# A change to a kernel

A Trainium2 kernel in raw Bass. Each change is traced through the code before it is run; then its result is given, and at the end why.

## The inputs

From the reference program:

~~~python
D_MODEL = 1024
BATCH = 1
SEQ = 256
DEPTH = 2
HEAD_DIM = 64
EPS = 1e-6
N_BRANCH = 3
CONV_WIDTH = D_MODEL
CONV_KERNEL = 31
RET_HEADS = 4
RET_QK_DIM = D_MODEL // RET_HEADS
RET_V_DIM = 2 * RET_QK_DIM
RET_CHUNK = 128
RET_THETA = 10000.0
ATTN_HEADS = D_MODEL // HEAD_DIM
ATTN_KV_HEADS = 4
ATTN_WINDOW = 128
ATTN_BLOCK = 128
ROPE_THETA = 500000.0
ROPE_DIM = HEAD_DIM // 4
IN_SPLITS = (
    2 * CONV_WIDTH,
    CONV_WIDTH,
    RET_HEADS * RET_QK_DIM,
    RET_HEADS * RET_QK_DIM,
    RET_HEADS * RET_V_DIM,
    RET_HEADS * RET_V_DIM,
    ATTN_HEADS * HEAD_DIM,
    ATTN_KV_HEADS * HEAD_DIM,
    ATTN_KV_HEADS * HEAD_DIM,
    ATTN_HEADS * HEAD_DIM,
    N_BRANCH * D_MODEL,
)
IN_WIDTH = sum(IN_SPLITS)
D_MIX = D_MODEL
N_Q_HEADS = 8
N_KV_HEADS = 2
GQA_GROUP = N_Q_HEADS // N_KV_HEADS
D_ATTN = N_Q_HEADS * HEAD_DIM
D_KV = N_KV_HEADS * HEAD_DIM
WINDOW = 128
ATT_BLOCK = 128
N_BUCKETS = 32
MAX_DISTANCE = 128
D_CONV = D_MIX // 4
CONV_WIDTH_2 = 3
def setup_inputs(seed=0):
    out = dict(first_inputs(seed))
    for name, value in second_inputs(seed + 1).items():
        if name != "x":
            out[name + "_2"] = value
    return out
def setup_inputs(seed=0):
    import zlib
    import numpy as np
    out = dict(_drawn_inputs(seed))
    spreads = {}
    factors = {'conv_b': 4.766,
     'conv_ln_g': 7.603,
     'conv_ln_b': 8.0,
     'q_norm_g': 8.0,
     'k_norm_g': 8.0,
     'attn_sink': 8.0,
     'norm1_g_2': 6.029,
     'norm2_g_2': 8.0,
     'q_norm_g_2': 8.0,
     'k_norm_g_2': 8.0,
     'attn_sink_2': 22.073,
     'sgu_b_2': 8.0,
     'out_norm_g_2': 6.944}
    for name, (base, spread) in spreads.items():
        noise = np.random.default_rng([zlib.crc32(name.encode()), seed]).standard_normal(out[name].shape)
        drawn = base * np.exp(spread * noise) if base else spread * noise
        out[name] = __import__('jax').numpy.asarray(drawn.astype(out[name].dtype))
    for name, factor in factors.items():
        out[name] = (out[name] * factor).astype(out[name].dtype)
    return out
~~~

## The kernel

This version passes the check below. Parts that the changes do not touch are left out, as marked.

~~~python
import numpy as np
from contextlib import ExitStack
import concourse.bass as bass
from concourse import mybir
F32 = mybir.dt.float32
F32R = mybir.dt.float32r
U32 = mybir.dt.uint32
ACT = mybir.ActivationFunctionType
ALU = mybir.AluOpType
AX = mybir.AxisListType
P = 128
DEPTH = 2
D = 1024
KT = D // P
T = 256
# ... lines 16 to 20 left out
CH = 512
# ... lines 22 to 132 left out
        self.engine, self.sem, self.n = engine, sem, 0
# ... lines 134 to 177 left out
def first_layer(nc, env, l, inp):
# ... lines 179 to 184 left out
    h_hi, h_lo = env["h_hi"], env["h_lo"]
# ... lines 186 to 233 left out
    with ExitStack() as cx:
        psA = cx.enter_context(nc.psum_tensor("f_psA" + tag, [P, 4, CH], F32))
        psS = cx.enter_context(nc.psum_tensor("f_psS" + tag, [P, 4, CH], F32))
        names = """diag_ready acc_read small_ready small_read
# ... lines 238 to 241 left out
        S = {n: cx.enter_context(nc.semaphore("f_" + n + tag)) for n in names}
# ... lines 243 to 250 left out
        for name, count in (("norm", 4), ("tq0", 2), ("tq1", 2), ("tk", 2)):
            small[name] = m
            m += count
        m_attention = m
        small_after = {}
        for name, count in (("attn_act", 4), ("rs0", 1), ("rs1", 1), ("ro0", 2), ("ro1", 2), ("rs2", 1), ("ro2", 2), ("rs3", 1), ("ro3", 2),
                            ("conv", 2)):
            small_after[name] = m
            m += count
# ... lines 260 to 263 left out
        with nc.Block() as block:
            @block.sync
            def _(sp):
# ... lines 267 to 280 left out
                        sp.wait_ge(S["ada_done"], HALF_MOD)
                        sp.dma_start(Xr[:, :, :], x_dram if l else inp["x"]).then_inc(G["in_x"], 16)
                        if l == 0:
                            sp.wait_ge(S["conv_u"], 1)
                            sp.dma_start(PA[:, :], inp["par1"][1, :, :]).then_inc(G["in_pa"], 16)
                        else:
                            sp.wait_ge(S["r_og"], 8)
                            sp.dma_start(env["par2"], inp["par2"][0, :, :]).then_inc(G["in_pa"], 16)
                    sp.wait_ge(G["unit_done"], g0 + u + 1 - NRAW)
                    env["load"](sp, g0 + u)
                if l == 0:
                    sp.wait_ge(S["x_done"], 4)
                    sp.dma_start(x_dram, Xr[:, :, :]).then_inc(G["x_out"], 16)
            @block.tensor
            def _(pe):
                def small_bank(i):
                    if i >= 4:
                        pe.wait_ge(S["small_read"], i - 3)
                    return psS[:, i % 4, :]
                def transposes(first, src, banks=range(4)):
                    for b in banks:
                        bank = small_bank(first + b)
                        for kk in range(2):
                            for t in range(NT):
                                c = 2 * b + kk
                                last = nc.tensor.transpose(bank[:, kk * T + t * P:kk * T + (t + 1) * P],
                                                           src[:, t, c * P:(c + 1) * P], ident[:, :])
# ... lines 308 to 313 stand in the diff
                    for kk in range(2):
                        for t in range(NT):
                            c = 2 * b + kk
                            last = nc.tensor.matmul(bank[:, kk * T + t * P:kk * T + (t + 1) * P], Xr[:, t, c * P:(c + 1) * P], rt[:, t, :],
                                                    start=True, stop=True)
                    last.then_inc(S["small_ready"], 1)
                for s in steps:
                    name, kind, j, n = s["name"], s["kind"], s["j"], s["n"]
                    if s["ns"] and n + s["ns"] > 4 and kind != "T":
                        pe.wait_ge(S["acc_read"], n + s["ns"] - 4)
                    if kind == "B":
                        u = s["u"]
                        pe.wait_ge(G["lo_ready"], g0 + u + 1)
                        wh, wl = w_hi[:, (g0 + u) % NW, :], w_lo[:, (g0 + u) % NRAW, :]
                        if name == "out0":
                            pe.wait_ge(S["act_lo"], 1)
                        elif name == "out2":
                            pe.wait_ge(S["small_read"], small["attn_act"] + 4)
                        elif name == "out1a":
                            pe.wait_ge(S["small_read"], small["ro1"] + 2)
                        elif name == "out1b":
                            pe.wait_ge(S["small_read"], small["ro3"] + 2)
                        xh, xl = (a_hi, a_lo) if name in ("out0", "out1a", "out1b", "out2") else (h_hi, h_lo)
                        for f in range(2):
                            for kt in range(KT):
                                if u == 0 and f == 0 and kt % 2 == 0:
                                    pe.wait_ge(S["small_read"], small["norm"] + kt // 2 + 1)
# ... lines 341 to 345 left out
                    elif kind == "A":
                        for v in range(s["nu"]):
# ... lines 348 to 352 left out
                            for t in range(NT):
                                for k in range(4):
                                    kt = (4 * v + k) % KT
                                    ts_ = slice(t * P, (t + 1) * P)
                                    for i, (x, w) in enumerate(fp32_pieces(h_hi, h_lo, wh, wl)):
# ... lines 358 to 362 left out
                    elif name == "tq":
                        for b in range(2):
                            bank = small_bank(small[f"tq{j}"] + b)
                            pe.wait_ge(S["a_qn"], NT * (j + 1))
                            for kk in range(2):
                                for t in range(NT):
                                    c = 2 * b + kk
                                    last = nc.tensor.transpose(bank[:, kk * T + t * P:kk * T + (t + 1) * P],
                                                               qn[:, t, j, c * P:(c + 1) * P], ident[:, :])
                            last.then_inc(S["small_ready"], 1)
                    elif name == "tk":
                        for b in range(2):
                            bank = small_bank(small["tk"] + b)
                            pe.wait_ge(S["a_qn"], NT * 3)
                            for kk in range(2):
                                for t in range(NT):
                                    c = 2 * b + kk
                                    last = nc.tensor.transpose(bank[:, kk * T + t * P:kk * T + (t + 1) * P],
                                                               kd[:, t, c * P:(c + 1) * P], ident[:, :])
                            last.then_inc(S["small_ready"], 1)
                    elif name in ("conv_mean", "conv_var"):
                        i = int(name == "conv_var")
                        pe.wait_ge(S["ones_ready"], 1)
                        bank = small_bank(small["conv"] + i)
                        pe.wait_ge(S[("conv_y", "conv_sq")[i]], 1)
                        for kt in range(KT):
                            last = nc.tensor.matmul(bank[:, 0:T], ones[:, :], (cy, tmpx8)[i][:, kt, :], start=kt == 0, stop=kt == KT - 1)
                        last.then_inc(S["small_ready"], 1)
                    elif name == "attn_start":
                        def scores(p):
                            if p:
                                pe.wait_ge(S["s_masked"], p)
                            for hh in range(2):
                                r = slice(64 * hh, 64 * hh + 64)
                                for t in range(NT):
                                    last = nc.tensor.matmul(psS[:, hh, t * T:(t + 1) * T], qT[r, p, t * P:(t + 1) * P],
                                                            kT[r, p // 2, :], start=True, stop=True)
                            last.then_inc(S["s_ready"], 1)
                        pe.wait_ge(S["small_read"], m_attention)
                        scores(0)
                    elif name == "attn_probs":
# ... lines 404 to 408 left out
                        for hh in range(2):
                            for t in range(NT):
                                for jt in range(2):
                                    c = (t * 2 + jt) * P
                                    last = nc.tensor.transpose(psS[:, 2 + hh, c:c + P],
# ... lines 414 to 427 left out
                        pe.wait_ge(S["s_masked"], 8)
                        pe.wait_ge(S["acc_read"], by[("attn_values", 7)]["n"] + 1)
                        transposes(small["attn_act"], ag)
                    elif name == "ret_scores":
                        bank = small_bank(small[f"rs{j}"])
                        pe.wait_ge(S["acc_read"], by[("rk", j)]["n"] + 1)
                        q, k_ = (x[:, 2 * (j % 2):2 * (j % 2) + 2, :] for x in (rqT, rkT))
                        for jt in range(2):
                            for k in range(2):
                                last = nc.tensor.matmul(bank[:, jt * T:(jt + 1) * T], k_[:, k, jt * P:(jt + 1) * P],
                                                        q[:, k, :], start=k == 0, stop=k == 1)
                        last.then_inc(S["small_ready"], 1)
                    elif name == "ret_values":
                        pe.wait_ge(S["acc_read"], max(n - 2, by[("rv", j)]["n"] + 2))
                        pe.wait_ge(S["small_read"], small[f"rs{j}"] + 1)
                        for t in range(NT):
                            for jt in range(2):
                                last = nc.tensor.matmul(psA[:, (n + t) % 4, :], dec[:, j % 2, jt * T + t * P:jt * T + (t + 1) * P],
                                                        rv[:, j % 2, jt, :], start=jt == 0, stop=jt == 1)
                        last.then_inc(S["ro_ready"], 1)
                    elif name == "ret_out":
                        for b in range(2):
                            bank = small_bank(small[f"ro{j}"] + b)
                            pe.wait_ge(S["r_og"], 2 * j + 2)
                            for kk in range(2):
                                for t in range(NT):
                                    c = 2 * b + kk
# ... lines 455 to 460 stand in the diff
                    tanh_of.append((s["name"], s["n"], s["n"] + 1 if s["name"] == "cgate" else s["n"] + 2))
                elif s["name"] in ("agate", "rgate"):
                    tanh_of += [(s["name"], s["n"] + t, s["n"] + t + 1) for t in range(NT)]
            tanh_at = {n: q for q, (_, n, _) in enumerate(tanh_of)}
            @block.scalar
            def _(act):
                converted = env["heads"]
                def heads(upto):
                    while converted[0] <= g0 + min(upto, U1 + 1):
                        g = converted[0]
                        act.wait_ge(raw_in[g % NRAW], 16 * (g // NRAW + 1))
                        if g >= NW:
                            act.wait_ge(G["unit_done"], g - NW + 1)
                        nc.scalar.activation(w_hi[:, g % NW, :], raw[:, g % NRAW, :], ACT.Copy).then_inc(G["hi_ready"], 1)
                        converted[0] += 1
                def half_tanh(n):
                    q = tanh_at[n]
                    if q >= 4:
                        act.wait_ge(S["acc_read"], tanh_of[q - 4][2])
                    nc.scalar.activation(tmp[:, q % 4, :], psA[:, n % 4, :], ACT.Tanh, scale=0.5).then_inc(S["tanh_ready"], 1)
                def cast_heads(first, dst, banks):
                    for b in range(banks):
                        act.wait_ge(S["small_ready"], first + b + 1)
                        nc.scalar.activation(dst[:, 2 * b:2 * b + 2, :], psS[:, (first + b) % 4, :].rearrange("p (a n) -> p a n", a=2),
                                             ACT.Copy, scale=0.5).then_inc(S["act_hi"], 1)
                heads(0)
                act.wait_ge(G["in_pa"], 16 * (l + 1))
                for kt in range(KT):
                    act.wait_ge(S["small_ready"], small["norm"] + kt // 2 + 1)
                    nc.scalar.activation(h_hi[:, kt, :], psS[:, (small["norm"] + kt // 2) % 4, (kt % 2) * T:(kt % 2 + 1) * T],
# ... lines 491 to 493 left out
                for s in steps:
# ... lines 495 to 521 left out
                    elif name == "out0":
                        act.wait_ge(S["m_sum"], j + 1)
                        act.wait_ge(G["unit_done"], done("g0", 3))
                        nc.scalar.activation(h_hi[:, 2 * j:2 * j + 2, :], mf[:, 2 * j:2 * j + 2, :], ACT.Copy, scale=0.5).then_inc(S["m_hi"], 1)
# ... lines 526 to 530 left out
                    elif name == "conv_centre":
                        act.wait_ge(S["small_read"], small["conv"] + 1)
                        nc.scalar.activation(tmpx8, cy[:, :, :], ACT.Square).then_inc(S["conv_sq"], 1)
                    elif name == "conv_scale":
                        act.wait_ge(S["small_read"], small["conv"] + 2)
# ... lines 536 to 542 left out
                    elif name in ("tq", "tk"):
                        m = small[f"tq{j}" if name == "tq" else "tk"]
                        dst = qT if name == "tq" else kT
                        for b in range(2):
                            act.wait_ge(S["small_read"], m + b)
                            act.wait_ge(S["small_ready"], m + b + 1)
                            k = (4 * j if name == "tq" else 0) + 2 * b
                            nc.scalar.activation(dst[:, k:k + 2, :].rearrange("p a n -> p (a n)"), psS[:, (m + b) % 4, :], ACT.Copy).then_inc(S["small_read"], 1)
# ... lines 551 to 569 left out
                    elif name == "attn_probs":
# ... lines 571 to 575 left out
                        for hh in range(2):
                            nc.scalar.activation(pt[:, hh, :], psS[:, 2 + hh, :], ACT.Copy).then_inc(S["pt_read"], 1)
# ... lines 578 to 592 left out
            def _(pool):
# ... lines 594 to 612 left out
            def _(dve):
# ... lines 614 to 632 left out
                def cast_rests(first, dst_hi, dst_lo, banks):
                    for b in range(banks):
                        casts[0] += 1
                        dve.wait_ge(S["act_hi"], casts[0])
                        V.scalar_tensor_tensor(dst_lo[:, 2 * b:2 * b + 2, :].rearrange("p a n -> p (a n)"), psS[:, (first + b) % 4, :], 0.5,
                                               dst_hi[:, 2 * b:2 * b + 2, :].rearrange("p a n -> p (a n)").bitcast(F32),
                                               ALU.mult, ALU.subtract).then_inc(S["small_read"], 1)
# ... lines 640 to 645 left out
                for kt in range(KT):
                    dve.wait_ge(S["h_hi_ready"], kt - kt % 2 + 2)
                    ins = V.scalar_tensor_tensor(h_lo[:, kt, :], psS[:, (small["norm"] + kt // 2) % 4, (kt % 2) * T:(kt % 2 + 1) * T],
                                                 par["norm_g"][:, kt:kt + 1], h_hi[:, kt, :].bitcast(F32), ALU.mult, ALU.subtract)
                    ins.then_inc(S["small_read"], 1) if kt % 2 else own.step(ins)
# ... lines 651 to 694 left out
                for s in steps:
# ... lines 696 to 758 left out
                    elif name in ("out0", "out1a", "out1b", "out2"):
# ... lines 760 to 772 left out
                        if name == "out0":
                            dve.wait_ge(S["m_hi"], j + 1)
                            V.scalar_tensor_tensor(h_lo[:, 2 * j:2 * j + 2, :].rearrange("p a n -> p (a n)"), m, 0.5,
                                                   h_hi[:, 2 * j:2 * j + 2, :].rearrange("p a n -> p (a n)").bitcast(F32),
# ... lines 777 to 779 left out
                    elif name == "conv_centre":
                        dve.wait_ge(S["conv_y"], 1)
                        m = small["conv"]
                        dve.wait_ge(S["small_read"], m)
                        dve.wait_ge(S["small_ready"], m + 1)
                        V.tensor_tensor(cy[:, :, :], cy[:, :, :], bc8(psS[:, m % 4, 0:T]), ALU.subtract).then_inc(S["small_read"], 1)
                    elif name == "conv_scale":
                        m = small["conv"]
                        dve.wait_ge(S["small_ready"], m + 2)
                        V.tensor_scalar(rtw, psS[:, (m + 1) % 4, 0:T], EPS, None, ALU.add).then_inc(S["small_read"], 1)
# ... lines 790 to 806 left out
                    elif name == "attn_start":
                        def masked(p):
# ... lines 809 to 812 left out
                            V.tensor_tensor(sm[:, p % 2, :].rearrange("p (a n) -> p a n", a=2), psS[:, 0:2, :], mask, ALU.add).then_inc(S["s_masked"], 1)
# ... lines 814 to 847 left out
                    elif name == "ret_scores":
# ... lines 849 to 851 left out
                        V.scalar_tensor_tensor(dec[:, j % 2, :], psS[:, m % 4, :], 1.0 / 16, dec[:, j % 2, :],
                                               ALU.mult, ALU.mult).then_inc(S["small_read"], 1)
# ... lines 854 to 856 left out
                        for t in range(NT):
                            b = 12 * j + 6 * t
                            own.step(V.bn_stats(BST[:, b:b + 6], o[t]))
                        own.wait()
                        for t in range(NT):
                            b = 12 * j + 6 * t
                            ins = V.bn_aggr(MV[:, 4 * j + 2 * t:4 * j + 2 * t + 2], BST[:, b:b + 6])
                            ins.then_inc(S["r_var"], 1) if t else own.step(ins)
                        if j < 2:
                            decay_arg(j + 2)
                        dve.wait_ge(S["r_rstd"], j + 1)
                        for t in range(NT):
                            V.tensor_scalar(rog[:, t, :], o[t], MV[:, 4 * j + 2 * t:4 * j + 2 * t + 1], RRS[:, 2 * j + t:2 * j + t + 1],
                                            ALU.subtract, ALU.mult).then_inc(S["acc_read"], 1)
                        dve.wait_ge(S["acc_read"], n + 2)
                        for t in range(NT):
                            V.tensor_tensor(rog[:, t, :], rog[:, t, :], rg[:, j % 2, t, :], ALU.mult).then_inc(S["r_og"], 1)
                    elif name == "ret_out":
                        k = 4 * (j % 2)
                        cast_rests(small[f"ro{j}"], a_hi[:, k:k + 4, :], a_lo[:, k:k + 4, :], 2)
                    elif name == "final":
                        dve.wait_ge(G["in_x"], 16 * (l + 2))
                        for t in range(NT):
                            x = Xr[:, t, j * CH:(j + 1) * CH]
                            V.tensor_tensor(x, A[t], x, ALU.add).then_inc(S["x_done"], 1)
                    if s["nu"] and u_tap0 <= s["u"] < u_tap1:
# ... lines 883 to 888 stand in the diff
def clear_sems(nc, S):
    nums = sorted(s.num for s in S.values())
    first = 0
    for i in range(1, len(nums) + 1):
        if i == len(nums) or nums[i] != nums[i - 1] + 1:
            nc.gpsimd.sem_clear(range(nums[first], nums[i - 1] + 1))
            first = i
def persistent(nc, env, cx, inp):
    pb = arena(nc, (nc.sbuf_base + 31) // 32 * 32)
    env["h_hi"] = pb("k_hhi", [P, KT, T], F32R)
    env["h_lo"] = pb("k_hlo", [P, KT, T], F32R)
    env["ident"] = pb("k_ident", [P, P])
    env["mods"] = [pb("k_mod0", [P, 48]), pb("k_mod1", [P, 48])]
    env["xss"] = pb("k_xss", [P, 2 * NT])
    env["rstd"] = pb("k_rstd", [P, NT])
    env["gain2"] = pb("k_gain2", [P, KT])
    env["mhalf"] = pb("k_mhalf", [P, NT])
    env["X_at"] = pb.at[0]
    env["X"] = pb("k_x", [P, NT, D])
    env["base"] = pb.at[0]
    env["const1"] = pb("k_const1", [P, COFF["iota"][0] - COFF["cosr"][0]])
    env["par1"] = pb("k_par1", [P, P1N])
    env["base1"] = pb.at[0]
    env["peer_at"] = env["X_at"] + 11264 + 3840 + 12288
    q = arena(nc, env["peer_at"])
    env["peer_ring"] = q("q_raw", [P, RING, D]), q("q_hi", [P, RING, D], F32R), q("q_lo", [P, RING, D], F32R)
# ... lines 915 to 1002 left out
def prepare(nc, env, inp):
# ... lines 1004 to 1016 left out
    with ExitStack() as cx:
        psb = cx.enter_context(nc.psum_tensor("p_psb", [P, CH], F32))
        names = "in_c in_rel c_tanh_ready c_sum c_ready neg_row half_set bias_mm bias_rows".split()
        S = {n: cx.enter_context(nc.semaphore("p_" + n)) for n in names}
        with nc.Block() as block:
            @block.sync
            def _(sp):
# ... lines 1024 to 1036 left out
            def _(act):
# ... lines 1038 to 1047 left out
            def _(pool):
# ... lines 1049 to 1054 left out
            def _(pe):
# ... lines 1056 to 1059 left out
            def _(dve):
# ... lines 1061 to 1069 left out
def second_mixer(nc, env, l, inp):
    x_dram, G, Q, g0 = env["xd"], env["G"], env["Q"], DEPTH * U1 + l * U2
# ... lines 1072 to 1076 left out
    h_hi, h_lo = env["h_hi"], env["h_lo"]
# ... lines 1078 to 1118 left out
    with ExitStack() as cx:
        psA = cx.enter_context(nc.psum_tensor("s_psA" + str(l), [P, 4, CH], F32))
        psS = cx.enter_context(nc.psum_tensor("s_psS" + str(l), [P, 4, CH], F32))
        names = """in_caus in_bias g1_ready g1_read diag_ready acc_read small_ready small_read
# ... lines 1123 to 1126 left out
        S = {n: cx.enter_context(nc.semaphore("s_" + n + str(l))) for n in names}
# ... lines 1128 to 1130 left out
        for name, count in (("norm", 4), ("tq", 2), ("tk", 1), ("ts", 1), ("ta", 2)):
            small[name] = m
            m += count
        n_out = [by[("outb", c)]["n"] for c in range(2)]
        with nc.Block() as block:
            @block.sync
            def _(sp):
                n1 = COFF["iota"][0]
                sp.dma_start(caus[:, :], inp["consts"][:, n1 + P:n1 + 2 * P]).then_inc(S["in_caus"], 16)
                sp.dma_start(sgw[:, :, :].rearrange("p g t -> p (g t)"), inp["sgw"][l, :, :]).then_inc(S["in_bias"], 16)
                rows = env["bias_rows"]
                sp.wait_ge(G["bias_out"], 16)
                sp.dma_start(bt[:, :, :], bass.AP(rows.tensor, P - 1, [[H2 * BIAS_N - 1, P], [BIAS_N, H2], [1, T]])).then_inc(S["in_bias"], 16)
                for u in range(NRAW, U2):
                    sp.wait_ge(G["unit_done"], g0 + u + 1 - NRAW)
                    env["load"](sp, g0 + u)
                sp.wait_ge(S["small_read"], small["ta"] + 2)
                for i in range(RING):
                    sp.dma_start(q_raw[:, i, :], inp["down"][l * ND + i, :, :]).then_inc(Q["raw" + str(i)], 16)
                sp.wait_ge(S["x_done"], 4)
                sp.dma_start(x_dram, Xr[:, :, :]).then_inc(G["x_out"], 16)
            @block.tensor
            def _(pe):
                def small_bank(i):
                    if i >= 4:
                        pe.wait_ge(S["small_read"], i - 3)
                    return psS[:, i % 4, :]
                def two_tiles(m, tile, ready=None):
                    bank = small_bank(m)
                    for kk in range(2):
# ... lines 1161 to 1166 stand in the diff
                    bank = small_bank(small["norm"] + b)
                    for kk in range(2):
                        for t in range(NT):
                            c = 2 * b + kk
                            last = nc.tensor.matmul(bank[:, kk * T + t * P:kk * T + (t + 1) * P], Xr[:, t, c * P:(c + 1) * P], diag[:, t, :],
                                                    start=True, stop=True)
                    last.then_inc(S["small_ready"], 1)
                for s in steps:
                    name, kind, j, n = s["name"], s["kind"], s["j"], s["n"]
                    if s["ns"] and n + s["ns"] > 4 and kind != "T":
                        pe.wait_ge(S["acc_read"], n + s["ns"] - 4)
                    if kind in "BC":
                        u = s["u"]
                        pe.wait_ge(G["lo_ready"], g0 + u + 1)
                        wh, wl = w_hi[:, (g0 + u) % NW, :], w_lo[:, (g0 + u) % NRAW, :]
                        for f in range(2):
                            for kt in range(KT):
                                c = kt * 256
                                if kind == "B":
                                    ops = [(w[:, c + f * P:c + (f + 1) * P], x[:, kt, :]) for w, x in fp32_pieces(wh, wl, h_hi, h_lo)]
                                else:
                                    ops = [(x[:, kt, f * P:(f + 1) * P], w[:, c:c + 256]) for x, w in fp32_pieces(h_hi, h_lo, wh, wl)]
                                for i, (a, b) in enumerate(ops):
                                    last = nc.tensor.matmul(psA[:, n % 4, f * T:(f + 1) * T], a, b,
                                                            start=kt == 0 and i == 0, stop=kt == KT - 1 and i == 2)
                        last.then_inc(G["unit_done"], 1)
                    elif kind == "A":
                        for v in range(2):
# ... lines 1195 to 1197 left out
                            for t in range(NT):
                                for k in range(4):
# ... lines 1200 to 1202 left out
                                    for i, (x, w) in enumerate(fp32_pieces(h_hi, h_lo, wh, wl)):
# ... lines 1204 to 1206 left out
                        if name == "kvsu":
                            pe.wait_ge(S["small_read"], small["norm"] + 4)
                            for c in range(KT):
                                last = nc.tensor.matmul(psS[:, 2 + c // 4, (c % 4) * P:(c % 4 + 1) * P], G1[:, c:c + 1].to_broadcast([P, P]),
# ... lines 1211 to 1213 left out
                    elif kind == "H":
                        u, first = s["u"], name == "outb"
                        if first:
                            pe.wait_ge(S["small_read"], small["ts"] + 1)
                            pe.wait_ge(S["c_n"], 2)
                        else:
                            pe.wait_ge(S["small_read"], small["ta"] + 2)
# ... lines 1221 to 1237 left out
                    elif name == "scores":
                        pe.wait_ge(S["small_read"], small["tk"] + 1)
                        if j:
                            pe.wait_ge(S["s_masked"], 2 * j)
                        for hh in range(2):
                            r = slice(64 * hh, 64 * hh + 64)
                            nc.tensor.matmul(psS[:, hh, 0:P], qT[r, j, 0:P], kT[r, j // 2, 0:P], start=True, stop=True)
                            last = nc.tensor.matmul(psS[:, hh, P:P + T], qT[r, j, P:T], kT[r, j // 2, :], start=True, stop=True)
                        last.then_inc(S["s_ready"], 1)
                    elif name == "probs":
# ... lines 1248 to 1251 left out
                        for hh in range(2):
                            for c in range(3):
                                last = nc.tensor.transpose(psS[:, 2 + hh, c * P:(c + 1) * P], sm[:, j % 2, hh * 384 + c * P:hh * 384 + (c + 1) * P], ident[:, :])
# ... lines 1255 to 1259 left out
                        for hh in range(2):
                            nc.tensor.matmul(psA[:, n % 4, hh * 64:hh * 64 + 64], pt[:, hh, 0:P], av[:, 0, v], start=True, stop=True)
                            for jt in range(2):
                                last = nc.tensor.matmul(psA[:, n % 4, 128 + hh * 64:128 + hh * 64 + 64], pt[:, hh, (1 + jt) * P:(2 + jt) * P],
                                                        av[:, jt, v], start=jt == 0, stop=jt == 1)
                        last.then_inc(S["o_ready"], 1)
                    elif name == "sgu":
                        pe.wait_ge(S["acc_read"], n - 3)
                        pe.wait_ge(S["g_vn"], 1)
                        pe.wait_ge(S["w_masked"], 1)
                        for t in range(NT):
                            for g in range(4):
                                last = nc.tensor.matmul(psA[:, n % 4, t * 256 + g * 64:t * 256 + (g + 1) * 64], sgw[:, g, :],
                                                        sv[:, t, g * 64:(g + 1) * 64], start=True, stop=True)
                        last.then_inc(S["g_mm"], 1)
                    elif name == "conv_mean":
                        pe.wait_ge(S["acc_read"], n - 3)
                        pe.wait_ge(S["c_sq"], 1)
                        for k in range(2):
                            last = nc.tensor.matmul(psA[:, n % 4, 0:T], ones[:, :], ch[:, k, :], start=k == 0, stop=k == 1)
                        last.then_inc(S["c_mm"], 1)
                    elif name == "sgu_t":
                        pe.wait_ge(S["pt_read"], 8)
                        pe.wait_ge(S["y_n"], 2)
                        two_tiles(small["ts"], lambda kk, t: ys[:, t, kk * P:(kk + 1) * P])
                    elif name == "attn_t":
                        pe.wait_ge(S["s_masked"], 8)
# ... lines 1287 to 1292 stand in the diff
                def heads(upto):
                    while converted[0] <= g0 + min(upto, U2 - 1):
                        g = converted[0]
                        act.wait_ge(raw_in[g % NRAW], 16 * (g // NRAW + 1))
                        act.wait_ge(G["unit_done"], g - NW + 1)
                        nc.scalar.activation(w_hi[:, g % NW, :], raw[:, g % NRAW, :], ACT.Copy).then_inc(G["hi_ready"], 1)
                        converted[0] += 1
                act.wait_ge(S["mod_here"], 1)
                for kt in range(KT):
                    act.wait_ge(S["small_ready"], small["norm"] + kt // 2 + 1)
                    ins = nc.scalar.activation(hv[:, kt, :], psS[:, (small["norm"] + kt // 2) % 4, (kt % 2) * T:(kt % 2 + 1) * T], ACT.Identity,
                                               scale=GS1[:, kt:kt + 1], bias=SH1[:, kt:kt + 1])
                    ins.then_inc(S["small_read" if kt % 2 else "hv_ready"], 1)
                for name, j in ACT2:
                    s = by.get((name, j))
                    n = s["n"] if s else None
                    if (name, j) in HI2:
                        heads(HI2[name, j])
                    if name in ("q", "kvsu"):
                        act.wait_ge(G["unit_done"], g0 + s["u"] + s["nu"])
                        w = CH if name == "q" else P
                        for t in range(NT):
                            i = (0 if name == "q" else 2) + t
                            nc.scalar.activation(tmp[:, i, 0:w], psA[:, (n + t) % 4, 0:w], ACT.Square).then_inc(S["a_sq"], 1)
                    elif name == "sv":
                        act.wait_ge(S["acc_read"], n + 1)
                        nc.scalar.activation(tmp[:, 0, :], sv[:, :, :].rearrange("p t n -> p (t n)"), ACT.Square).then_inc(S["g_sq"], 1)
                    elif name == "g1":
                        for b in range(2):
                            act.wait_ge(S["g1_ready"], b + 1)
                            nc.scalar.activation(g1[:, b * CH:(b + 1) * CH], psS[:, 2 + b, :], ACT.Copy).then_inc(S["g1_read"], 1)
# ... lines 1324 to 1335 left out
                    elif name == "probs":
# ... lines 1337 to 1339 left out
                        for hh in range(2):
                            nc.scalar.activation(pt[:, hh, :], psS[:, 2 + hh, 0:384], ACT.Copy).then_inc(S["pt_read"], 1)
# ... lines 1342 to 1359 left out
                    elif name == "sgu_t":
                        act.wait_ge(S["small_ready"], small["ts"] + 1)
                        for kk in range(2):
                            nc.scalar.activation(a_hi[:, 6 + kk, :], psS[:, small["ts"] % 4, kk * T:(kk + 1) * T], ACT.Copy,
                                                 scale=par["gain"][:, 6 + kk:7 + kk]).then_inc(S["a_hi_ready"], 1)
                    elif name == "attn_t":
                        for i in range(2):
                            act.wait_ge(S["small_ready"], small["ta"] + i + 1)
                            for kk in range(2):
                                kt = 2 * i + kk
                                nc.scalar.activation(a_hi[:, kt, :], psS[:, (small["ta"] + i) % 4, kk * T:(kk + 1) * T], ACT.Copy,
# ... lines 1371 to 1381 left out
            def _(pool):
# ... lines 1383 to 1412 left out
            def _(dve):
# ... lines 1414 to 1426 left out
                dve.wait_ge(G["in_pa"], 16 * (DEPTH + l + 1))
# ... lines 1428 to 1432 left out
                for kt in range(KT):
                    if kt % 2:
                        dve.wait_ge(S["small_read"], small["norm"] + kt // 2 + 1)
                    else:
                        dve.wait_ge(S["hv_ready"], kt // 2 + 1)
                    own.link(V.tensor_copy(h_hi[:, kt, :], hv[:, kt, :]))
                    ins = V.tensor_tensor(h_lo[:, kt, :], hv[:, kt, :], h_hi[:, kt, :].bitcast(F32), ALU.subtract)
# ... lines 1440 to 1448 left out
                for name, j in DVE2:
# ... lines 1450 to 1520 left out
                    elif name == "tq":
                        for b in range(2):
                            dve.wait_ge(S["small_ready"], small["tq"] + b + 1)
                            V.tensor_copy(qT[:, 2 * b:2 * b + 2, :].rearrange("p a n -> p (a n)"), psS[:, (small["tq"] + b) % 4, :]).then_inc(S["small_read"], 1)
                    elif name == "tk":
                        dve.wait_ge(S["small_ready"], small["tk"] + 1)
                        V.tensor_copy(kT[:, :, :].rearrange("p a n -> p (a n)"), psS[:, small["tk"] % 4, :]).then_inc(S["small_read"], 1)
                    elif name == "masked":
# ... lines 1529 to 1532 left out
                        V.tensor_tensor(s2[:, :, 0:P], psS[:, 0:2, 0:P], bt[:, 2 * j:2 * j + 2, P:T], ALU.add).then_inc(S["s_masked"], 1)
                        V.tensor_tensor(s2[:, :, P:384], psS[:, 0:2, P:384], bt[:, 2 * j:2 * j + 2, :], ALU.add).then_inc(S["s_masked"], 1)
# ... lines 1535 to 1575 left out
                    elif name == "sgu_t":
                        dve.wait_ge(S["a_hi_ready"], 4)
                        for kk in range(2):
                            ins = V.scalar_tensor_tensor(a_lo[:, 6 + kk, :], psS[:, small["ts"] % 4, kk * T:(kk + 1) * T], par["gain"][:, 6 + kk:7 + kk],
                                                         a_hi[:, 6 + kk, :].bitcast(F32), ALU.mult, ALU.subtract)
                            ins.then_inc(S["small_read"], 1) if kk else own.step(ins)
# ... lines 1582 to 1585 left out
                    elif name == "attn_t":
                        for i in range(2):
                            dve.wait_ge(S["a_hi_ready"], 6 + 2 * i)
                            for kk in range(2):
                                kt = 2 * i + kk
                                ins = V.scalar_tensor_tensor(a_lo[:, kt, :], psS[:, (small["ta"] + i) % 4, kk * T:(kk + 1) * T], par["gain"][:, kt:kt + 1],
                                                             a_hi[:, kt, :].bitcast(F32), ALU.mult, ALU.subtract)
                                ins.then_inc(S["small_read"], 1) if kk else own.step(ins)
# ... lines 1594 to 1621 left out
def peer(nc, env, l, inp):
# ... lines 1623 to 1625 left out
    more = l < DEPTH - 1
    Xr, ident, xss, RS, mod, GS2 = env["X"], env["ident"], env["xss"], env["rstd"], env["mods"][l], env["gain2"]
    SH2 = mod[:, 24:32]
    h_hi, h_lo = env["h_hi"], env["h_lo"]
# ... lines 1630 to 1645 left out
    after = arena(nc, B_at + NT * D * 4, tag)
# ... lines 1647 to 1675 left out
    with ExitStack() as cx:
        ps = cx.enter_context(nc.psum_tensor("e_ps" + str(l), [P, 8, CH], F32))
# ... lines 1678 to 1680 left out
        S = {n: cx.enter_context(nc.semaphore("e_" + n + str(l))) for n in names}
        raw_in = [Q["raw0"], Q["raw1"], Q["raw2"]]
        psD = lambda n: ps[:, n % 4, 0:T]
        psS = lambda i: ps[:, 4 + i % 2, :]
        psW = lambda g: ps[:, 4 + g % 4, :].rearrange("p (k n) -> p n k", k=GROUP)
        psY = lambda t, c: ps[:, 4 + 2 * t + c, :]
# ... lines 1687 to 1693 left out
        with nc.Block() as block:
            @block.sync
            def _(sp):
# ... lines 1697 to 1706 left out
                for i in range(RING, NU):
# ... lines 1708 to 1719 left out
                    if more and i in NEXT_LOADS:
# ... lines 1721 to 1724 left out
                        env["load"](sp, DEPTH * U1 + U2 + k)
# ... lines 1726 to 1732 left out
            def _(pool):
# ... lines 1734 to 1741 left out
            def _(pe):
                def down(n):
# ... lines 1744 to 1747 left out
                    for kt in range(KT):
# ... lines 1749 to 1751 left out
                        for i, (w, h) in enumerate(fp32_pieces(hi[:, r, c], lo[:, r, c], h_hi[:, kt, :], h_lo[:, kt, :])):
                            last = nc.tensor.matmul(psD(n), w, h, start=kt == 0 and i == 0, stop=kt == KT - 1 and i == 2)
                    last.then_inc(S["unit_done"], 1)
                def scores(h):
                    pe.wait_ge(S["psd_read"], 2 * h + 2)
                    if h >= 2:
                        pe.wait_ge(S["sc_copied"], h - 1)
                    for t in range(NT):
                        for k in range(2):
                            last = nc.tensor.matmul(psS(h)[:, (2 * t + k) * NE:(2 * t + k + 1) * NE], qp[:, h % 2, k, t * P:(t + 1) * P],
                                                    keys[:, 2 * h + k, :], start=True, stop=True)
                    last.then_inc(S["score_mm"], 1)
                def gates(g):
                    pe.wait_ge(S["hot1_ready"], g + 1)
                    pe.wait_ge(S["hot2_ready"], g + 1)
                    pe.wait_ge(S["hot1_act"], g + 1)
                    if g >= 4:
                        pe.wait_ge(S["w_read_act"], g - 3)
                    for k in range(GROUP):
                        last = nc.tensor.matmul(ps[:, 4 + g % 4, k * NE:(k + 1) * NE], hot2[:, g % HOTS, k, :], hot1[:, g % HOTS, k, :],
                                                start=True, stop=True)
                    last.then_inc(S["w_mm"], 1)
                def up(x):
                    lo_wait(pe, ND + x)
                    pe.wait_ge(S["g_lo_ready"], x + 1)
                    b, r = x % 2, (ND + x) % RING
                    for t in range(NT):
                        tok = slice(t * P, (t + 1) * P)
                        for i, g, w in ((0, g_hi, hi), (1, g_hi, lo), (2, g_lo, hi)):
                            for c in range(2):
# ... lines 1782 to 1787 stand in the diff
                        for t in range(NT):
                            c = 2 * b + kk
                            last = nc.tensor.matmul(ps[:, 4 + b, kk * T + t * P:kk * T + (t + 1) * P], Xr[:, t, c * P:(c + 1) * P], diag[:, t, :],
                                                    start=True, stop=True)
                    last.then_inc(S["norm_mm"], 1)
                down(0)
                down(1)
                pe.wait_ge(S["in_keys"], 16)
                for h in range(1, 8):
                    down(2 * h)
                    down(2 * h + 1)
                    scores(h - 1)
                down(PQ)
                scores(7)
                for n in range(PQ + 1, PQ + FIRST):
                    down(n)
                pe.wait_ge(S["sc_copied"], 8)
                pe.wait_ge(S["iv_ready"], 1)
                for i in range(3):
                    for t in range(NT):
                        last = nc.tensor.transpose(ps[:, 4 + i, t * P:(t + 1) * P], iv[:, i, t, :], ident[:, :])
                    last.then_inc(S["picks_mm"], 1)
                for g in range(GROUPS):
                    gates(g)
                    n = staged_after(g)
                    if n is not None:
                        down(n)
                for n in range(PQ + FIRST + STAGED, ND):
                    down(n)
                pe.wait_ge(S["psd_read"], ND)
                for c in range(KT):
                    last = nc.tensor.matmul(ps[:, c // 4, (c % 4) * P:(c % 4 + 1) * P], mod[:, 40 + c:41 + c].to_broadcast([P, P]), ident[:, :],
                                            start=True, stop=True)
                last.then_inc(S["gate_mm"], 1)
# ... lines 1822 to 1827 stand in the diff
                    act.wait_ge(raw_in[i % RING], 16 * (i // RING + 1))
                    if i >= RING:
                        act.wait_ge(S["unit_done"], i - RING + 1)
                    nc.scalar.activation(hi[:, i % RING, :], raw[:, i % RING, :], ACT.Copy).then_inc(Q["hi_ready"], 1)
                def take(n):
                    act.wait_ge(S["unit_done"], n + 1)
                    x = n - PQ
                    if x < 0:
                        h, k = divmod(n, 2)
                        if h >= 2 and k == 0:
                            act.wait_ge(S["score_mm"], h - 1)
                        ins = nc.scalar.activation(qp[:, h % 2, k, :], psD(n), ACT.Copy)
                    elif x < FIRST:
                        ins = nc.scalar.activation(A[:, x, :], psD(n), ACT.Gelu)
                    elif x < FIRST + STAGED:
                        if x == FIRST:
                            act.wait_ge(G["x_out"], 16 * (l + 2))
                        ins = nc.scalar.activation(B[:, x - FIRST, :], psD(n), ACT.Gelu)
                    else:
                        w = x - FIRST - STAGED
                        if w >= 2:
                            act.wait_ge(S["weighted"], w - 1)
                        ins = nc.scalar.activation(gact[:, w % 2, :], psD(n), ACT.Gelu)
                    ins.then_inc(S["psd_read"], 1)
                def scores_out(h):
                    act.wait_ge(S["score_mm"], h + 1)
                    nc.scalar.activation(sc[:, h, :, :].rearrange("p a n -> p (a n)"), psS(h), ACT.Copy).then_inc(S["sc_copied"], 1)
# ... lines 1855 to 1876 left out
                for kt in range(KT):
                    act.wait_ge(S["norm_mm"], kt // 2 + 1)
                    nc.scalar.activation(hv[:, kt, :], ps[:, 4 + kt // 2, (kt % 2) * T:(kt % 2 + 1) * T], ACT.Identity,
# ... lines 1880 to 1910 left out
                for x in range(NE):
# ... lines 1912 to 1920 left out
                    if x == FREE + 4:
                        act.wait_ge(S["gate_mm"], 1)
                        act.wait_ge(S["g_lo_ready"], FREE)
                        nc.scalar.activation(gate[:, :].rearrange("p (a n) -> p a n", a=2), ps[:, 0:2, :], ACT.Copy).then_inc(S["gate_ready"], 1)
# ... lines 1925 to 1931 left out
            def _(dve):
# ... lines 1933 to 2019 left out
                for kt in range(KT):
                    dve.wait_ge(S["hv_ready"], kt + 1)
                    own.link(V.tensor_copy(h_hi[:, kt, :], hv[:, kt, :]))
                    V.tensor_tensor(h_lo[:, kt, :], hv[:, kt, :], h_hi[:, kt, :].bitcast(F32), ALU.subtract).then_inc(S["h_lo_ready"], 1)
# ... lines 2024 to 2035 left out
                for i, dst in enumerate((i1T, i2T, gT)):
                    dve.wait_ge(S["picks_mm"], i + 1)
                    V.tensor_copy(dst[:, :], ps[:, 4 + i, 0:T]).then_inc(S["picks_copied"], 1)
# ... lines 2039 to 2070 left out
                if more:
                    for _ in range(2):
# ... lines 2073 to 2079 left out
                dve.wait_ge(G["in_x"], 16 * (DEPTH + 2 + l))
# ... lines 2081 to 2092 left out
def program(nc, inp):
    env = dict(xd=inp["out"], bias_rows=inp["bias_rows"])
    with ExitStack() as cx:
        persistent(nc, env, cx, inp)
        prepare(nc, env, inp)
        for l in range(DEPTH):
            first_layer(nc, env, l, inp)
        for l in range(DEPTH):
# ... lines 2101 to 2132 left out
def first_arrays(x, norm_g, w_in, b_gate, conv_dw, conv_b, conv_ln_g, conv_ln_b, ret_decay, q_norm_g, k_norm_g,
                 attn_sink, w_conv_out, w_ret_out, w_attn_out, w_out):
    weights = dict(w_in=w_in, w_conv_out=w_conv_out, w_ret_out=w_ret_out, w_attn_out=w_attn_out, w_out=w_out)
    ws1 = np.empty((DEPTH * U1, P, UNIT), np.float32)
    for l in range(DEPTH):
        for u, (w, r0, c0, layout) in enumerate(SRC1):
            ws1[l * U1 + u] = unit_array(weights[w][l], r0, c0, layout)
    par = np.empty((DEPTH, P, P1N), np.float32)
    for l in range(DEPTH):
# ... lines 2142 to 2148 left out
def second_arrays(c_2, rel_bias_2, w_ada_2, b_ada_2, norm1_g_2, norm2_g_2, w_in_2, q_norm_g_2, k_norm_g_2, attn_sink_2,
# ... lines 2150 to 2153 left out
    ws2 = np.empty((DEPTH * U2, P, UNIT), f)
    ada = np.empty((DEPTH * MODS, P, D), f)
    par = np.empty((DEPTH, P, P2N), f)
    for l in range(DEPTH):
# ... lines 2158 to 2174 left out
    return dict(c=np.tile(c_2[0], (P, 1)),
                rel=rel_bias_2, pick=pick, ada=ada, par2=par,
                sgw=np.ascontiguousarray(sgu_w_2.transpose(0, 3, 1, 2).reshape(DEPTH, P, 4 * P)),
                keys=np.ascontiguousarray(peer_sub_keys_2.transpose(0, 4, 1, 2, 3).reshape(DEPTH, P, 16 * NE)),
                down=np.concatenate([peer_wq_2.reshape(DEPTH, KT, P, PQ, P).transpose(0, 3, 2, 1, 4).reshape(DEPTH, PQ, P, D),
                                     peer_down_2.reshape(DEPTH, NE, NE, KT, P).transpose(0, 1, 4, 3, 2).reshape(DEPTH, NE, P, D)],
                                    axis=1).reshape(DEPTH * ND, P, D),
                up=peer_up_2.reshape(DEPTH * NE, NE, D)), ws2
# ... lines 2183 to 2204 left out
~~~

## The check

Each version is built for the chip and then run in the instruction-level simulator with its race detector on. The run must end, and the outputs must be finite and agree with the reference within bounds. A version can fail by a data race, a semaphore race, a deadlock, NaN or inf, wrong values, a read of memory that it has not written, or a refusal by the build. The simulator fills memory that was never written with NaN and refuses most reads of bytes that still belong to an earlier tile. The race detector takes semaphore waits and drains, with what follows from them, as order. Queue order serves between TensorE's matmuls and transposes, except in the row-tile case below; on another engine it does not order a compute instruction's write after an earlier compute instruction's read, whatever the distance. It also counts as data races, when nothing orders them, two engines on one PSUM bank and 32-partition quadrant, reads included; two matmuls from different row tiles of one tiling mode into one bank and quadrant; and two Pool instructions in which different Q7 cores both read or both write the same 16 partitions, the cores being counted from each operand's start partition. A wait on an engine's compute instruction covers its earlier compute instructions. Most reads of SBUF or PSUM bytes last written under another tensor's name are refused, padding included.

## Change 1, to the kernel above

~~~diff
--- before.py
+++ after.py
@@ -308,6 +308,8 @@
                         last.then_inc(S["small_ready"], 1)
                 pe.wait_ge(G["in_id"], 16)
                 pe.wait_ge(G["in_x"], 16 * (l + 1))
+                if l:
+                    keep_warm(nc, psS[:, 3, :], env, 10)
                 pe.wait_ge(S["diag_ready"], NT)
                 for b in range(4):
                     bank = small_bank(small["norm"] + b)
@@ -455,6 +457,8 @@
                                     last = nc.tensor.transpose(bank[:, kk * T + t * P:kk * T + (t + 1) * P],
                                                                rog[:, t, c * P:(c + 1) * P], ident[:, :])
                             last.then_inc(S["small_ready"], 1)
+                pe.wait_ge(S["small_read"], m)
+                keep_warm(nc, psS[:, 3, :], env, 24)
             tanh_of = []
             for s in steps:
                 if s["name"] in ("glu_b", "cgate"):
@@ -883,6 +887,9 @@
                         known = 2 * TAPS * (j + 1 if name == "glu_a" else j if name == "glu_b" else 4)
                         taps(min(known, int(taps_total * sum(tap_share[:s["u"] + s["nu"] - u_tap0]) / sum(tap_share))))
         clear(nc, S)
+def keep_warm(nc, bank, env, count):
+    for _ in range(count):
+        nc.tensor.matmul(bank[:, 0:T], env["h_hi"][:, 0, 0:P], env["h_hi"][:, 0, :], start=True, stop=True)
 def clear(nc, S):
     clear_sems(nc, S)
     nc.all_engine_barrier()
@@ -1161,6 +1168,7 @@
                         for t in range(NT):
                             last = nc.tensor.transpose(bank[:, kk * T + t * P:kk * T + (t + 1) * P], tile(kk, t), ident[:, :])
                     last.then_inc(S["small_ready"], 1)
+                keep_warm(nc, psS[:, 3, :], env, 14 if l else 10)
                 pe.wait_ge(S["const_ready"], 1)
                 pe.wait_ge(S["diag_ready"], NT)
                 for b in range(4):
@@ -1287,6 +1295,8 @@
                         pe.wait_ge(S["y_n"], 4)
                         for b in range(2):
                             two_tiles(small["ta"] + b, lambda kk, t: ya[:, t, (2 * b + kk) * P:(2 * b + kk + 1) * P])
+                pe.wait_ge(S["small_read"], m)
+                keep_warm(nc, psS[:, 3, :], env, 48)
             @block.scalar
             def _(act):
                 converted = env["heads"]
@@ -1782,6 +1792,7 @@
                                 last = nc.tensor.matmul(psY(t, c), g[:, b, tok], w[:, r, c * CH:(c + 1) * CH],
                                                         start=x == 0 and i == 0, stop=x == NE - 1 and i == 2)
                     last.then_inc(S["unit_done"], 1)
+                keep_warm(nc, ps[:, 7, :], env, 14)
                 pe.wait_ge(S["diag_ready"], NT)
                 for b in range(4):
                     for kk in range(2):
@@ -1822,6 +1833,8 @@
                 pe.wait_ge(S["w_read_act"], GROUPS)
                 for x in range(NE):
                     up(x)
+                if l + 1 < DEPTH:
+                    keep_warm(nc, ps[:, 7, :], env, 44)
             @block.scalar
             def _(act):
                 def head(i):
~~~

### Trace

1. The hunks in order.
 - Hunk 1 (`first_layer`, `pe` start): for `l` = 1, 10 matmuls into `psS[:, 3, 0:256]`, before the `diag_ready` wait.
 - Hunk 2 (`first_layer`, `pe` end): a wait for `small_read` >= `m`, then 24 matmuls into `psS` bank 3.
 - Hunk 3: defines `keep_warm`, which reads `env["h_hi"][:, 0, :]` and writes `bank[:, 0:T]` with `start=True, stop=True` and no increment.
 - Hunk 4 (`second_mixer`, `pe` start): 10 or 14 matmuls into `psS` bank 3, before `const_ready` and `diag_ready`.
 - Hunk 5 (`second_mixer`, `pe` end): a wait for `small_read` >= `m`, then 48 matmuls into `psS` bank 3.
 - Hunk 6 (`peer`, `pe` start): 14 matmuls into `ps[:, 7, 0:256]`.
 - Hunk 7 (`peer`, `pe` end, `l` = 0 only): 44 matmuls into `ps[:, 7, 0:256]`, with no wait before them.

2. Operands of `keep_warm`. The stationary is `h_hi[:, 0, 0:P]`, [128, 128]; the moving is `h_hi[:, 0, :]`, [128, 256]. Both are F32R in SBUF, like the operands the kernel already multiplies. The output is 256 fp32 = 1024 bytes, inside one 2 KiB bank, and covers all 128 partitions; with the [128, 128] stationary, no row or column tiling arises. `T` is a module constant, and `env["h_hi"]` is the persistent `k_hhi`. The form is legal.

3. Hunk 1: are the bytes of `h_hi` written, and who overwrites them? Layer 0 writes `h_hi` under the same persistent name, and `clear` with `nc.all_engine_barrier()` stands between the layers. Layer 1's first new write is on ScalarE, after `act.wait_ge(S["small_ready"], small["norm"] + kt // 2 + 1)`. That increment is on a later TensorE matmul, so it covers the 10 added ones. Bank 3 is next written by the norm group `b` = 3 on the same queue, also with `start=True`. The overwritten contents were a previous layer's and lie behind the barrier.

4. Hunk 2: what is `m`, and can the wait be met? The first loop gives 4 + 2 + 2 + 2 = 10 (`m_attention`). The second adds 4 + 1 + 1 + 2 + 2 + 1 + 2 + 1 + 2 + 2 = 18, so `m` = 28 unless lines 260 to 263 change it, and these are left out. No printed line of this `pe` function assigns `m`.
 The increments are norm 4, tq and tk 6, `attn_act` 4, the four `ret_scores` 4, the four `ret_out` pairs 8, conv 2: total 28. The wait asks for the whole total, so no subset of increments can meet it early. It stands after every small bank's matmul on the queue, and no consumer needs the added matmuls. No deadlock appears.

5. Hunk 2: which reads of bank 3 remain? The final conv index is 27, and 27 % 4 = 3. VectorE's `V.tensor_scalar(rtw, psS[:, (m + 1) % 4, 0:T], ...)` carries `then_inc(S["small_read"], 1)`, so the wait covers it. ScalarE's `cast_heads` reads precede VectorE's `cast_rests` through `act_hi`, and those also increment `small_read`. The attention copies of `psS[:, 2 + hh, :]` come before later reuse of those banks by TensorE. `h_hi[:, 0, :]` was last written by ScalarE at `out0`, `j` = 0; the final projection's A steps read `h_hi` on this queue earlier, though their wait is in left-out lines 348 to 352. Nothing printed is open here.

6. Hunk 4: the added matmuls stand before `pe.wait_ge(S["diag_ready"], NT)`, so that wait does not order them; the boundary between the phases orders them after the earlier phase's readers of the bank. `clear` ends in `nc.all_engine_barrier()` for `first_layer`. The ends of `second_mixer` and `peer` are left out, so whether they call it is not visible. `h_hi` holds data from the earlier phase; its next writer, VectorE, runs behind `small_ready` through ScalarE's `hv_ready` or `small_read`, which covers the added reads. No fault is visible in this place.

7. Hunk 5: norm 4 + tq 2 + tk 1 + ts 1 + ta 2 = 10 = `m`. The increments are 4 on ScalarE for norm, then 2, 1, 1 and 2 on VectorE, again 10. The sync queue already waits for `small["ta"] + 2`, the same value. The index at bank 3 can be norm 3 or tk-side index 7 (ts: 4 + 2 + 1 = 7, 7 % 4 = 3). The ts reads by ScalarE and VectorE finish before VectorE's `small_read` increment, since VectorE first waits `a_hi_ready` >= 4. The `g1` and `pt` copies of bank 3 precede the ts transposes, which wait `pt_read` >= 8. The wait does its work.

8. Hunk 6: the norm group writes `ps[:, 4 + b, ...]` for `b` = 0..3, so bank 7 is rewritten afterwards by `b` = 3 with `start=True`, in TensorE order. `h_hi` is rewritten by VectorE only after `hv_ready`, which follows `norm_mm`. This closes.

9. Hunk 7: does bank 7 hold anything live after the `up` loop? The definition is `psY = lambda t, c: ps[:, 4 + 2 * t + c, :]`. The four accumulators are (0,0) bank 4, (0,1) bank 5, (1,0) bank 6, (1,1) bank 7.
 In `up(x)` the matmul goes to `psY(t, c)` with `start=x == 0 and i == 0, stop=x == NE - 1 and i == 2`. At `x` = 0 the group opens, at a middle trip it adds, and at `x` = `NE` - 1 it closes, with `last.then_inc(S["unit_done"], 1)`. Bank 7 then holds the finished sums for tokens 128..255, output columns 512..1023.

10. Is there a wait between that increment and the first added matmul? The printed lines are `for x in range(NE): up(x)` and then directly `if l + 1 < DEPTH: keep_warm(nc, ps[:, 7, :], env, 44)`. For `l` = 0, 1 < 2 holds, so 44 matmuls are issued. Unlike hunks 2 and 5, there is no wait for a reader.
 The result must still be taken out of PSUM by VectorE or ScalarE, since DMA and GpSimd cannot reach PSUM. The reading lines are among 2073 to 2092, left out. Whatever they are, the full sums exist only once the last `up` matmul has run. Nothing on TensorE between there and the overwrite waits for the reader, and the added matmuls increment nothing that a reader could wait on.

11. The effect: `start=True` overwrites columns 0..255 of bank 7, so half of `psY(1, 1)` can be replaced by products of `h_hi`. TensorE's writes and the reader's access are two engines on the same bank and quadrants with no order. The Trainium skill's page on PSUM says the hardware neither arbitrates nor stalls in that case and raises a collision. Even a read of the bank's other 256 columns would conflict, since guarding is by bank and quadrant. The corrupted values would also be wrong, but the race is present on every schedule.

12. Weighing: the first six hunks show no failure on the printed lines; their waits cover bank 3 and the early writes precede `start=True` norm groups. Hunk 7 writes a live accumulator bank with no order against its reader. The forecast is a data race on `ps` bank 7 at the end of `peer` for `l` = 0; wrong values rank second, as the same overwrite's consequence.

Verdict before the run: it fails with a data race (chance of passing: 4 in 100).

### Result

The version failed with a data race.

~~~text
PsumBankConflict: PSUM bank conflict (core 0): DVE READ(e_ps0) and the earlier PE WRITE(e_ps0) both use PSUM bank 7, partitions 0-31, and nothing orders them: the earlier instruction is PE instruction #12619 and engine DVE is only synchronized with PE instructions through #12587.
Prior Instruction I-19912 :  PE Matmult out=[dt.float32@e_ps0_set+3584:[[4096, 128], [1, 256]]] in=[dt.float32r@k_hhi_49_set:[[2048, 128], [1, 256]], dt.float32r@k_hhi_49_set:[[2048, 128], [1, 128]]] start_tensor_calc=True stop_tensor_calc=True tile_size=(128, 128) tile_position=(0, 0) 
Current Instruction I-23704 : DVE TensorTensor out=[dt.float32@e_prod0_12917_set+1536:[[2048, 128], [1, 512]]] in=[dt.float32@e_ps0_set+3584:[[4096, 128], [1, 512]], dt.float32@e_gate0_12918_set+512:[[1024, 128], [1, 512]]] op=AluOpType.mult  update:S[e_prod_done0]++1
~~~

## Trying a fix

Steps 9 to 11 found it: PE #12619, 32 past the covered #12587, is an added write to `e_ps0`+3584, bank 7; DVE's multiply I-23704 reads `psY(1, 1)` there. Bank 3 is outside `psY`, and `psd_read` >= `ND` already covers its `psD` readers.

~~~diff
--- before.py
+++ after.py
@@ -1835,5 +1835,5 @@
                     up(x)
                 if l + 1 < DEPTH:
-                    keep_warm(nc, ps[:, 7, :], env, 44)
+                    keep_warm(nc, ps[:, 3, :], env, 44)
             @block.scalar
             def _(act):
~~~

The 44 matmuls now leave banks 4 to 7 to the final sums. The gate matmuls fill only banks 0 and 1, and the wait for `psd_read` >= `ND` orders ScalarE's last reads of bank 3 before them. No wait is added, so no deadlock can follow. The risk is a left-out ScalarE or VectorE line that uses bank 3 late in `peer`; that is unlikely, and a pass is expected. Chance of passing: 88 in 100.

The patched version passed the check.

The run confirms that the race is gone and that the check finds no other user of bank 3 in conflict, which the forecast had left open for left-out lines; the patched version was not run on a chip. The patch cures the fault: the finished sums stay untouched. It gives up nothing of the change, since all 44 matmuls keep their place and no wait is added. No printed line shows another place to mend.

## Why change 1 failed

The deciding rule, in the Trainium skill's page on PSUM and in the check, is that two engines on one bank and quadrant need an order between them. Before the change, the kernel had no TensorE write after the last `up` matmul in this phase, so a reader that waited for the finished sums met none.

A chip would be harmed: the page reports an error and wrong data for colliding reads, and `start=True` also overwrites finished sums that have not been read. That chip case was not run.

The trace in hindsight. The forecast was right. Steps 9 and 10 decided it, and both hold. The sums 28 and 10 in steps 4 and 7 recount correctly.

Step 10 did not see the reading lines; the message shows the read to be a VectorE multiply with the gate. Steps 5 and 6 left doubts on unprinted lines; the patched version keeps those added matmuls, and the check found no fault in them. Step 8 did not ask about bank 7's earlier readers across the unprinted phase boundary; the patched version still writes bank 7 there and passes, so the check found no conflict in that place. The second fault named, wrong values from the overwrite, does not show in the patched version.

To carry over. When dummy matmuls are added after an accumulation loop, work out from the bank formula which bank they write, and check that every access of another engine to that bank and its quadrants, above all the read of a finished sum, is ordered against them. A free bank or a wait for the reader both serve. The loop's own completion increment does not cover matmuls issued after it.
